# A change to a kernel

A Trainium2 kernel in raw Bass. Each change is traced through the code before it is run; then its result is given, and at the end why.

## The inputs

From the reference program:

~~~python
D_MODEL = 1024
BATCH = 1
SEQ = 512
DEPTH = 2
RMS_EPS = 1e-6
ROPE_THETA = 500000.0
HEAD_DIM = 64
ROPE_DIMS = HEAD_DIM // 4
Q_BLOCK = 128
NEG_INF = -1e30
MLSTM_HEADS = 4
MLSTM_HEAD_DIM = D_MODEL // 2 // MLSTM_HEADS
MLSTM_W = MLSTM_HEADS * MLSTM_HEAD_DIM
MLSTM_CHUNK = 64
CONV_WIDTH = 4
DIFF_HEADS = 4
DIFF_HEAD_DIM = D_MODEL // 2 // DIFF_HEADS // 2
DIFF_W = DIFF_HEADS * 2 * DIFF_HEAD_DIM
NSA_HEADS = D_MODEL // HEAD_DIM
NSA_KV_HEADS = 4
NSA_HEAD_DIM = HEAD_DIM
NSA_Q_W = NSA_HEADS * NSA_HEAD_DIM
NSA_KV_W = NSA_KV_HEADS * NSA_HEAD_DIM
CMP_BLOCK = 32
CMP_STRIDE = 16
CMP_HIDDEN = 256
SEL_BLOCK = 64
N_SEL = 6
N_LOCAL = 2
WINDOW = 256
NSA_Q_BLOCK = 32
FORCE_SCORE = 1e4
FFN_HIDDEN = -(-8 * D_MODEL // (3 * 256)) * 256
EVEN_SPLITS = (2 * MLSTM_W, MLSTM_W, MLSTM_W, MLSTM_HEADS, MLSTM_HEADS, DIFF_W, DIFF_W, DIFF_W)
ODD_SPLITS = (NSA_Q_W,) + (NSA_KV_W,) * 6 + (3 * NSA_HEADS,)
kernel_name = "hybrid_mlstm_diffattn_nsa_swiglu"
~~~

The reference program's inputs, by name, type and shape:

~~~text
x: float32 [1, 512, 1024]
l0_mix_norm: float32 [1024]
l0_w_in: float32 [1024, 3592]
l0_conv_w: float32 [4, 1024]
l0_b_igate: float32 [4]
l0_b_fgate: float32 [4]
l0_mlstm_norm: float32 [4, 128]
l0_lam_q1: float32 [64]
l0_lam_k1: float32 [64]
l0_lam_q2: float32 [64]
l0_lam_k2: float32 [64]
l0_diff_norm: float32 [4, 128]
l0_w_out: float32 [1024, 1024]
l0_ffn_norm: float32 [1024]
l0_w_gate: float32 [1024, 2816]
l0_w_up: float32 [1024, 2816]
l0_w_down: float32 [2816, 1024]
l1_mix_norm: float32 [1024]
l1_w_in: float32 [1024, 2608]
l1_cmp_pos_k: float32 [32, 64]
l1_cmp_w1_k: float32 [2048, 256]
l1_cmp_w2_k: float32 [256, 64]
l1_cmp_pos_v: float32 [32, 64]
l1_cmp_w1_v: float32 [2048, 256]
l1_cmp_w2_v: float32 [256, 64]
l1_b_gate: float32 [16, 3]
l1_w_out: float32 [1024, 1024]
l1_ffn_norm: float32 [1024]
l1_w_gate: float32 [1024, 2816]
l1_w_up: float32 [1024, 2816]
l1_w_down: float32 [2816, 1024]
final_norm: float32 [1024]
~~~

## The kernel

This version passes the check below. Parts that the changes do not touch are left out, as marked.

~~~python
from contextlib import ExitStack
import concourse.bass as bass
from concourse import mybir
ALU = mybir.AluOpType
ACT = mybir.ActivationFunctionType
AX = mybir.AxisListType
F32 = mybir.dt.float32
F32R = mybir.dt.float32r
P = 128
D = 1024
T = 512
KT = D // P
TT = T // P
# ... lines 14 to 16 left out
EPS = 1e-6
# ... lines 18 to 23 left out
LAM_INIT = 0.2
UNIT = HALF * P
VMW = 4 * (P + 1)
# ... lines 27 to 29 left out
C_CONV, C_MLN, C_DFN, C_POSK, C_POSV, PROWS = 40, 72, 76, 80, 96, 112
GAIN = [0, 8, 16, 24, 32]
K_IDENT, K_ONES, K_ROPEC, K_ROPES, K_CAUSAL, K_WIN = 0, 128, 256, 768, 1280, 1792
K_CADD, K_VIS, K_TRI, K_SEL, K_KLT, K_SA, K_SB, K_HALF, K_END = 2176, 2304, 2336, 2464, 2976, 3040, 3048, 3056, 3088
def shape_constants():
# ... lines 35 to 47 left out
    col = np.arange(P)
    c[:, K_CAUSAL + T - P:K_CAUSAL + T] = np.where(col[None, :] <= r[:, None], 0.0, -BIG)
# ... lines 50 to 52 left out
    for i in range(TT):
# ... lines 54 to 57 left out
    c[:, K_TRI:K_TRI + P] = r[:, None] <= col[None, :]
# ... lines 59 to 79 left out
AT = {unit: u for u, unit in enumerate(UNIT_LIST)}
FIRST = {name: AT[name, 0] for name, _ in UNIT_LIST}
WIDTH = {"IF": KT * 8, "GT": KT * 48, "DN0": UNIT, "DN1": UNIT}
def stage_of(u):
    return UNIT_LIST[u]
def loads_of(u):
# ... lines 86 to 92 stand in the diff
         + [("KC", 0), ("KC", 1), ("VC", 0), ("VC", 1), ("KS", 0), ("KS", 1), ("KW", 0), ("KW", 1)]
         + [("Q", m) for m in range(5)] + [("KCD", 0), ("Q", 5), ("Q", 6), ("Q", 7), ("GT", 0)]
         + [("VSW", i) for i in range(4)]
         + [("OC", k) for k in range(8)] + [("OB", k) for k in range(16)]
# ... lines 97 to 104 stand in the diff
        if kind in ("DN0", "DN1"):
            b, nxt = k % 2, 2
        elif kind in ("UP0", "UP1"):
            b, nxt = k % ABANKS, 0
        elif kind == "IF":
# ... lines 110 to 112 left out
        elif kind in ("QD", "KD", "QK", "O"):
# ... lines 114 to 124 left out
NSETS = TT * 2 * HEADS
# ... lines 126 to 146 left out
def tile_at(m, it=0, step=2):
    return slice(m * T, (m + 1) * T) if isinstance(it, int) else bass.ds(it * (step * T) + m * T, T)
def trunk(nc, A, consts, out):
    with ExitStack() as ctx:
# ... lines 151 to 157 left out
        def S(name):
            if name not in sems:
                sems[name] = ctx.enter_context(nc.semaphore(name))
            return sems[name]
        kc = place("shape_constants", K_END)
        par = place("feature_params", PROWS)
# ... lines 164 to 171 left out
        tmp = [place(f"work{s}", 516) for s in range(4)]
# ... lines 173 to 188 left out
        nmx = place("neg_max", 16)
        rsum = place("row_sum", 16)
# ... lines 191 to 196 left out
        def row(name, first, rows, dt=F32):
            return place(name, rows * T, dt, arena + 4 * first * T)
        qk = row("qk_m", 0, 8)
        vm = place("v_m", 4 * VMW, F32, arena + 4 * 8 * T)
        so = row("sig_o", 13, 4)
        qd = row("q_d", 17, 4)
# ... lines 203 to 208 stand in the diff
        osq = place("head_squares", P, F32, arena + 4 * (43 * T + 2 * P))
        mixh = [row("mix_high_m", 4, 4, F32R), row("mix_high_d", 21, 4, F32R)]
        mixl = [row("mix_low_m", 0, 4, F32R), row("mix_low_d", 17, 4, F32R)]
        xnat = row("x_rows", 29, 8)
        grow = row("gate_rows", 29, 8)
        prow = row("param_rows", 37, 1)
        lamv = row("lam_vectors", 38, 1)
        xsq = row("x_squares", 39, 2)
        ipre, fpre = row("i_pre", 41, 1)[0:4, :], row("f_pre", 42, 1)[0:4, :]
        Gh = row("ffn_high", 0, HT, F32R)
        Gl = row("ffn_low", HT, HT, F32R)
        qraw = row("q_raw", 0, 8)
        gpre = row("gate_pre", 31, 1)[0:48, :]
        selm = row("sel_mask", 0, 4)
        tk = row("topk_work", 4, 2)
        qrot = row("q_rot", 8, 8)
        ksd = row("k_sel_dup", 16, 4)
        kwd = row("k_win_dup", 20, 4)
        vsw = row("v_sel_win", 24, 4)
        oacc = row("o_rows", 28, 8)
        kvd = [row("k_cmp_dup", 28, 4), row("v_cmp_dup", 32, 4)]
        kph = row("cmp_in_high", 36, 4, F32R)
        kpl = row("cmp_in_low", 40, 4, F32R)
        sr = [row(f"score{s}", 36 + s if s < 3 else 6, 1) for s in range(4)]
        eT = [row(f"probs_T{s}", 39 + s if s < 3 else 7, 1) for s in range(4)]
        vcb = row("vc_blocks", 42, 2)
        vhid = [row(f"v_hidden{s}", 28 + s, 1) for s in range(2)]
        cT = [row(f"cmp_probs_T{i}", 36 + i, 1) for i in range(TT)]
        hrow = row("hidden_rows", 30, 1)
        hg = place("h_gained", KT * T, F32, y_at)
        orow = place("out_rows", KT * T, F32, y_at + 4 * KT * T)
        abank = [ctx.enter_context(nc.psum_tensor(f"acc{b}", [P, T], F32)) for b in range(ABANKS)]
        aux = ctx.enter_context(nc.psum_tensor("aux", [P, 4, T], F32))
        ident = kc[:, K_IDENT:K_IDENT + P]
        ones = kc[:, K_ONES:K_ONES + P]
        ropec, ropes = kc[:, K_ROPEC:K_ROPEC + T], kc[:, K_ROPES:K_ROPES + T]
        FIN = [[abank[2], abank[3]], [aux[:, 2, :], aux[:, 3, :]], [abank[1], aux[:, 1, :]], [abank[2], abank[3]]]
        TR = abank[2][:, 0:P]
        OUT = [abank[3][:, :], aux[:, 2, :]]
        def num(k):
            return (qk if k < 4 else qd)[:, (k % 4) * T:(k % 4 + 1) * T]
        def step(n):
            return (n // 16, n % 16 // 4, n % 4)
        def v_dst(name, i):
            if name == "VD":
                return vd[:, tcol(i)].rearrange("p (h n) -> p h n", n=P)
            return vm[:, i * VMW:(i + 1) * VMW].rearrange("p (h n) -> p h n", n=P + 1)[:, :, 0:P]
# ... lines 256 to 263 left out
        def ps(tile):
            b = BANK[tile][0]
            return abank[b] if b < ABANKS else aux[:, b - ABANKS, :]
        def col(m, n=P):
            return slice(m * n, (m + 1) * n)
        def tcol(m):
            return slice(m * T, (m + 1) * T)
        def bank_free(tile):
            return S(f"bank_free{BANK[tile][0]}")
        def wait_bank(eng, tile, it=0, per=0):
            n = BANK[tile][1]
            if n:
                eng.wait_ge(bank_free(tile), n + it * per)
        def wait_taken(eng, tile, it=0, per=0):
            eng.wait_ge(bank_free(tile), BANK[tile][1] + 1 + it * per)
# ... lines 279 to 325 left out
        def _(sp):
            sp.dma_start(kc[:, 0:256], consts[:, 0:256]).then_inc(S("ident_in"), 16)
# ... lines 328 to 368 left out
            sp.dma_start(kc[:, 256:K_END], consts[:, 256:K_END]).then_inc(S("consts_in"), 16)
# ... lines 370 to 379 left out
            sp.wait_ge(S("out_done"), 16 * TT)
        @block.tensor
        def _(pe):
# ... lines 383 to 388 left out
            def feature_unit(u, tile, y_ready=None, it=0, per=0, uses=0, mid=None):
# ... lines 390 to 392 left out
                for k in range(KT):
                    if y_ready:
                        pe.wait_ge(S(y_ready[0]), y_ready[1] + k)
                    mm = mm3(ps(tile)[:, :], wh[s][:, col(k)], wl[s][:, col(k)], yh[:, tcol(k)], yl[:, tcol(k)],
# ... lines 397 to 400 left out
            def token_unit(u, tiles, j, fresh=False):
                s = u % SPL
                unit_split(u)
                for i, tile in enumerate(tiles):
                    if j == 0:
                        wait_bank(pe, tile)
                    for kk in range(2):
# ... lines 408 to 411 left out
                        mm = mm3(ps(tile)[:, :], yh[:, y], yl[:, y], wh[s][:, tcol(kk)], wl[s][:, tcol(kk)],
                                 k == 0, k == KT - 1)
                mm.then_inc(S("unit_done"), 1)
            def narrow_unit(u, tile, n):
# ... lines 416 to 418 left out
                for k in range(KT):
                    mm = mm3(ps(tile)[0:n, :], wh[s][:, k * n:(k + 1) * n], wl[s][:, k * n:(k + 1) * n],
                             yh[:, tcol(k)], yl[:, tcol(k)], k == 0, k == KT - 1)
                mm.then_inc(S("unit_done"), 1)
            def norm_columns(n):
                pe.wait_ge(S("sq_sum"), 9 * n)
                for i in range(TT):
                    mm = pe.matmul(aux[:, 0, 2 * i:2 * i + 2], tmp[0][:, col(i)], ones[:, 0:2], start=True, stop=True)
                mm.then_inc(S("norm_cols"), 1)
            def norm_rows(n):
                pe.wait_ge(S("norm_diag"), n + 1)
                pe.matmul(aux[:, 1, :], ones, tmp[3][:, 0:T], start=True, stop=True).then_inc(S("norm_rows"), 1)
# ... lines 431 to 441 stand in the diff
                for q in range(4):
# ... lines 443 to 448 stand in the diff
                    norm_rows(0)
            narrow_unit(AT["IF", 0], ("IF", 0), 64)
            for j in range(4):
                token_unit(AT["VM", j], [("VM", i) for i in range(4)], j)
                if j == 2:
                    pe.wait_ge(S("gate_rows"), 7)
                    pe.wait_ge(S("consts_in"), 16)
                    for i in range(TT):
                        pe.transpose(aux[:, 0, 4 * i:4 * i + 4], grow[0:4, 3 * T + i * P:3 * T + (i + 1) * P],
                                     ident[0:4, 0:4])
                        mm = pe.transpose(aux[:, 0, 16 + 4 * i:20 + 4 * i],
                                          grow[0:4, 5 * T + i * P:5 * T + (i + 1) * P], ident[0:4, 0:4])
                    mm.then_inc(S("gate_cols"), 1)
                    for h in range(3):
                        pe.matmul(aux[:, 1 + h, :], kc[0:4, K_SEL + h * P:K_SEL + (h + 1) * P],
# ... lines 464 to 466 left out
            pe.matmul(aux[:, 0, :], kc[0:4, K_SEL + 3 * P:K_SEL + 4 * P],
                      grow[0:4, 6 * T:7 * T], start=True, stop=True).then_inc(S("negM_rows"), 1)
            def scores(n):
                m, h, i = step(n)
                if m == 0:
# ... lines 472 to 475 left out
                    else:
                        pe.wait_ge(S("d_max"), 2 * n)
# ... lines 478 to 481 left out
                else:
                    if i == 0:
                        pe.wait_ge(S("qk_done"), 2 * h + 2)
                    if n < 18:
                        pe.wait_ge(S("d_max"), 32)
                    else:
                        pe.wait_ge(S("m_weight"), n - 17)
                    for s in range(i + 1):
                        mm = pe.matmul(aux[:, n % 2, col(s)], qk[:, (4 + h) * T + s * P:(4 + h) * T + (s + 1) * P],
                                       qk[:, h * T + i * P:h * T + (i + 1) * P], start=True, stop=True)
                    mm.then_inc(S("m_scores"), 1)
            def probs_turn(n):
# ... lines 494 to 496 left out
                for s in range(n % 4 + 1):
                    mm = pe.transpose(aux[:, 3, col(s)], sn[2 * (n % 4)][:, col(s)], ident)
                mm.then_inc(S("d_turned"), 1)
            def values(n):
                m, h, i = step(n)
                if n == 0:
                    for k in range(TT):
                        wait_taken(pe, ("VD", k))
                if n == 16:
                    for k in range(TT):
# ... lines 507 to 511 left out
                    pe.wait_ge(S("d_probsT"), n + 1)
                else:
                    pe.wait_ge(S("m_weight"), n - 15)
                for s in range(i + 1):
                    if m == 0:
                        mm = pe.matmul(OUT[n % 2][:, 0:P], pT[n % 2][:, col(s)],
# ... lines 518 to 524 stand in the diff
                pe.wait_ge(S("o_scaled"), n + 1)
                if n:
                    pe.wait_ge(S("o_num"), n)
                pe.transpose(TR, osb[n % 2], ident).then_inc(S("o_turned"), 1)
            def burst(b):
                if b < 16:
# ... lines 531 to 545 left out
            def mixed_product(c, k, first, last):
                u, r = FIRST["WO0"] + c, tcol(k % 4)
                return mm3(ps(("WO0", c))[:, :], wh[u % SPL][:, col(k)], wl[u % SPL][:, col(k)],
# ... lines 549 to 765 left out
            def set_scores(n):
# ... lines 767 to 771 left out
                else:
                    pe.wait_ge(S("c_masked"), TT)
# ... lines 774 to 830 left out
        def _(act):
            def norm_y(n, m, it=0):
                act.activation(yh[:, tile_at(m, it)], hT[:, tile_at(m, it)], ACT.Copy,
                               scale=par[:, gain_at(n, m, it)]).then_inc(S("y_high"), 1)
# ... lines 835 to 841 left out
            def taken_scaled(dst, tile, i):
                act.activation(dst, ps(tile)[:, :], ACT.Copy, scale=rcol[:, i:i + 1]).then_inc(bank_free(tile), 1)
            for n, name in enumerate(("l0_mix_norm", "l0_ffn_norm", "l1_mix_norm", "l1_ffn_norm", "final_norm")):
                act.dma_start(prow[8 * n:8 * n + 8, 0:P], A[name].rearrange("(m p) -> m p", p=P))\
                   .then_inc(S("params_in"), 16)
            act.dma_start(prow[C_CONV:C_MLN, 0:P], A["l0_conv_w"].rearrange("j (m p) -> (j m) p", p=P))\
               .then_inc(S("params_in"), 16)
            act.dma_start(prow[C_MLN:C_DFN, 0:P], A["l0_mlstm_norm"]).then_inc(S("params_in"), 16)
            act.dma_start(prow[C_DFN:C_POSK, 0:P], A["l0_diff_norm"]).then_inc(S("params_in"), 16)
            act.dma_start(prow[C_POSK:C_POSV, 0:P], A["l1_cmp_pos_k"].rearrange("(c l) d -> c (l d)", l=2))\
               .then_inc(S("params_in"), 16)
            act.dma_start(prow[C_POSV:PROWS, 0:P], A["l1_cmp_pos_v"].rearrange("(c l) d -> c (l d)", l=2))\
               .then_inc(S("params_in"), 16)
            for i in range(TT):
                act.wait_ge(S("x_turned"), 2 * i + 2)
                b = 2 * i + 1
                act.activation(hT.rearrange("p (m t) -> p m t", t=T)[:, 4:8, col(i)],
                               ps(("X", b))[:, :].rearrange("p (m t) -> p m t", t=P), ACT.Copy)\
                   .then_inc(bank_free(("X", b)), 1)
            for b in range(8):
                wait_taken(act, ("X", b))
            act.wait_ge(S("par_ready"), 1)
# ... lines 864 to 879 left out
            def post(u):
                name, j = stage_of(u)
                if name in ("VM", "VD") and j == 3:
                    wait_unit(act, u)
                    for i in (0, 2):
                        act.activation(v_dst(name, i), ps((name, i))[:, :].rearrange("p (h n) -> p h n", n=P), ACT.Copy,
                                       scale=rcol[:, i:i + 1]).then_inc(bank_free((name, i)), 1)
                    if name == "VM":
                        act.wait_ge(S("negM_rows"), 4)
                        act.activation(nmb[:, tcol(3)], aux[:, 0, :], ACT.Copy).then_inc(S("negM_taken"), 1)
                elif name == "IF":
# ... lines 891 to 893 left out
                    act.activation(grow[0:4, 0:T], grow[0:4, 0:T], ACT.Exp, scale=-1.0).then_inc(S("f_soft"), 1)
                    act.wait_ge(S("f_soft"), 2)
                    act.activation(grow[0:4, 0:T], grow[0:4, 0:T], ACT.Ln, bias=1.0).then_inc(S("f_soft"), 1)
                elif name == "VM" and j == 1:
                    act.wait_ge(S("lam_sums"), 2)
                    act.activation(lame, lams, ACT.Exp).then_inc(S("lam_exps"), 1)
                elif name == "VM" and j == 2:
                    act.wait_ge(S("u_col"), 1)
                    act.activation(em2col, aux[:, 0, 16:32], ACT.Exp, scale=2.0).then_inc(S("exp_negm"), 1)
                    for h in range(3):
                        act.wait_ge(S("negM_rows"), h + 1)
                        act.activation(nmb[:, tcol(h)], aux[:, 1 + h, :], ACT.Copy).then_inc(S("negM_taken"), 1)
# ... lines 906 to 926 left out
                elif name in ("Q", "KS", "KW", "VC"):
# ... lines 928 to 932 left out
                    if (name, j) == ("Q", 4):
                        act.wait_ge(S("kc_product"), 1)
                        act.activation(kcd, ps(("KCD", 0))[:, 0:P], ACT.Copy).then_inc(bank_free(("KCD", 0)), 1)
# ... lines 936 to 981 left out
            def cmp_high(e):
# ... lines 983 to 988 left out
                act.activation(kph[:, c * CCOLS:(c + 1) * CCOLS].rearrange("p (g n) -> p g n", n=NCMP),
                               cmp_view(v, c), ACT.Identity,
                               bias=par[:, C_POSK + e:C_POSK + e + 1]).then_inc(S("cmp_high"), 1)
            def ffn_post(layer, t, c, it=0):
                n, per = HT * layer + t, 2
                if c == 0:
                    wait_taken(act, (f"UP{layer}", 2 * t), it, 1)
                    act.activation(tmp[2 * (t % 2)][:, 0:T], tmp[2 * (t % 2)][:, 0:T], ACT.Silu)\
                       .then_inc(S("silu"), 1)
                else:
                    act.wait_ge(S("ffn_prod"), n + 1 + it * per)
                    act.wait_ge(S("par_ready"), 1)
                    act.activation(Gh[:, tile_at(t, it, 2)], tmp[2 * (t % 2) + 1][:, 0:T], ACT.Copy)\
                       .then_inc(S("ffn_high"), 1)
            def down_post(layer, m, it=0):
                n = 2 + 2 * layer
                wait_taken(act, (f"DN{layer}", m), it, 1)
                act.wait_ge(S("par_ready"), 1)
                if n < 4:
                    norm_y(n, m, it)
                else:
                    act.activation(hg[:, tile_at(m, it)], hT[:, tile_at(m, it)], ACT.Copy,
                                   scale=par[:, gain_at(n, m, it)]).then_inc(S("gained"), 1)
# ... lines 1012 to 1027 left out
                    split_high(act, FIRST[f"DN{layer}"] + SPL + c)
                    if c % 2 and (layer, c) != (1, 15):
                        down_post(layer, c // 2)
            for u in range(SPL, SLOT0):
                split_high(act, u + SPL)
                post(u)
# ... lines 1034 to 1048 stand in the diff
                if n >= 2:
                    act.wait_ge(S("o_sum"), n - 1)
                act.activation(pT[n % 2][:, 0:w], aux[:, 3, 0:w], ACT.Copy).then_inc(S("d_probsT"), 1)
            def head_square(n):
                act.wait_ge(S("o_sum"), n + 1)
                if n:
                    act.wait_ge(S("o_sq"), n)
                act.activation(osq, OUT[n % 2][:, 0:P], ACT.Square, scale=(P * EPS) ** -0.5,
                               accum_out=hss[:, n:n + 1]).then_inc(S("o_sq"), 1)
            def head_scaled(n):
# ... lines 1059 to 1061 left out
                act.activation(osb[n % 2], OUT[n % 2][:, 0:P], ACT.Copy, scale=hrc[:, n:n + 1])\
                   .then_inc(S("o_scaled"), 1)
            def work(b):
                if 2 <= b < 18:
                    take_probs_T(b - 2)
                if 3 <= b < 35:
# ... lines 1068 to 1075 stand in the diff
                   .then_inc(S("mix_high"), 1)
            def silu(q):
                m = q // 2 + 4 * (q % 2)
                act.wait_ge(S("conv"), 3 * (q + 1))
                act.activation(qk[:, tcol(m)], tmp[2 + q % 2][:, 0:T], ACT.Silu).then_inc(S("qk_done"), 1)
            for s in range(SLOTS):
# ... lines 1082 to 1099 stand in the diff
                    head_high(4 + h)
                if s >= 17:
                    act.wait_ge(S("head_gated"), s - 16)
                    head_high(s - 17)
                if s >= 2:
                    work(2 * s - 3)
            act.wait_ge(S("o_num"), 31)
            head_high(3, slice(0, 3 * P))
            act.wait_ge(S("o_num"), 32)
# ... lines 1109 to 1118 left out
            for n in range(0, NSETS + 4, 2):
                for m in (n, n + 1):
# ... lines 1121 to 1127 left out
                    act.activation(sr[m % 4][:, 0:w], sr[m % 4][:, 0:w], ACT.Exp, scale=-1.0,
                                   bias=nmx[:, m % 16:m % 16 + 1], accum_out=rsum[:, m % 16:m % 16 + 1])\
                       .then_inc(S("s_exp"), 1)
                for m in (n - 4, n - 3):
                    if m >= 0 and on_act(m):
                        if m == 0:
                            act.wait_ge(S("c_sum"), 2 * TT)
                        take_probs(act, m)
            for q in range(8):
                i, half = TT - 1 - q // 2, q % 2
                act.wait_ge(S("rows_turned"), q + 1)
                act.activation(yh.rearrange("p (m t) -> p m t", t=T)[:, 4 * half:4 * half + 4, col(i)],
# ... lines 1140 to 1146 left out
            for h in range(2):
# ... lines 1148 to 1153 left out
                act.activation(hg[:, tokens], hT[:, tokens], ACT.Copy, scale=par[:, gain_at(4, 7)])\
                   .then_inc(S("half_gained"), 1)
                act.wait_ge(S("out_scale"), h + 1)
                for i in (2 * h, 2 * h + 1):
                    act.wait_ge(S("fin_high"), i + 1)
                    act.activation(orow[:, i * D + T:i * D + 2 * T], FIN[i][1][:, :], ACT.Copy,
                                   scale=rcol[:, i:i + 1]).then_inc(S("out_high"), 1)
        @block.vector
        def _(dve):
            def norm_low(n, m, it=0, step=1):
                dve.wait_ge(S("y_high"), 8 * n + m + 1 + it * 2)
                dve.scalar_tensor_tensor(out=yl[:, tile_at(m, it, 2)], in0=hT[:, tile_at(m, it, 2)],
                                         scalar=par[:, gain_at(n, m, it)],
                                         in1=yh[:, tile_at(m, it, 2)].bitcast(F32),
                                         op0=ALU.mult, op1=ALU.subtract).then_inc(S("y_low"), 1)
            def mean_square(n):
                if n == 0:
                    dve.wait_ge(S("x_sq"), TT)
# ... lines 1172 to 1175 left out
                dve.tensor_scalar(msq, src, 1.0 / D, EPS, ALU.mult, ALU.add).then_inc(S("msq"), 1)
            def norm_diag(n):
                dve.wait_ge(S("rcol"), n + 1)
                dve.tensor_tensor(tmp[3][:, 0:T].rearrange("p (i t) -> p i t", t=P),
                                  ident.unsqueeze(1).to_broadcast([P, TT, P]),
                                  rcol.unsqueeze(2).to_broadcast([P, TT, P]), ALU.mult).then_inc(S("norm_diag"), 1)
            def take(dst, tile, it=0, per=0, lo=0, hi=P, cols=slice(0, T)):
                return dve.tensor_tensor(dst, ps(tile)[lo:hi, cols], rinv[lo:hi, cols], ALU.mult)
            dve.wait_ge(S("ident_in"), 16)
# ... lines 1185 to 1200 stand in the diff
            for m in range(2, 4):
                norm_low(0, m)
            split_low(dve, 1)
            for m in range(4, KT):
                norm_low(0, m)
# ... lines 1206 to 1211 left out
            def lam_sums():
                for k in range(2):
                    a = lamv[:, 128 * k:128 * k + 64]
                    dve.tensor_tensor_reduce(a, a, lamv[:, 128 * k + 64:128 * k + 128], 1.0, 0.0, ALU.mult, ALU.add,
                                             lams[:, k:k + 1]).then_inc(S("lam_sums"), 1)
            def lam_full():
                dve.wait_ge(S("lam_exps"), 1)
                dve.tensor_scalar(neglam[:, 0:1], lame[:, 1:2], lame[:, 0:1], -LAM_INIT, ALU.subtract, ALU.add)\
# ... lines 1220 to 1222 left out
            def post(u):
# ... lines 1224 to 1227 left out
                elif name == "IF":
# ... lines 1229 to 1231 left out
                    dve.tensor_tensor(fpre, ps(("IF", 0))[32:36, :], rinv[32:36, :], ALU.mult)\
                       .then_inc(bank_free(("IF", 0)), 1)
# ... lines 1234 to 1239 left out
                elif name in ("VM", "VD") and j == 3:
                    wait_unit(dve, u)
                    for i in (1, 3):
                        dve.tensor_scalar(v_dst(name, i), ps((name, i))[:, :].rearrange("p (h n) -> p h n", n=P),
                                          rcol[:, i:i + 1], None, ALU.mult).then_inc(bank_free((name, i)), 1)
                elif name == "VSW":
                    if j == 0:
                        dve.wait_ge(S("gates_turned"), 1)
                        dve.tensor_tensor(gates.rearrange("p (i n) -> p i n", n=48),
                                          aux[:, 2, 0:192].rearrange("p (i n) -> p i n", n=48),
                                          bgate.unsqueeze(1).to_broadcast([P, TT, 48]), ALU.add)\
# ... lines 1251 to 1265 left out
                elif name in ("KS", "KW"):
# ... lines 1267 to 1271 left out
                    take(tmp[r % 2][:, 0:T], (name, j)).then_inc(bank_free((name, j)), 1)
# ... lines 1273 to 1276 left out
                elif name == "Q":
                    wait_unit(dve, u)
                    r = 12 + j
                    take(qraw[:, tcol(j)], ("Q", j)).then_inc(bank_free(("Q", j)), 1)
# ... lines 1281 to 1288 left out
                elif name in ("KC", "VC"):
# ... lines 1290 to 1301 left out
                    o.then_inc(bank_free((name, j)), 1)
                    for e in cmp_entries((name, j)):
                        cmp_low(e)
                elif name == "GT":
                    wait_unit(dve, u)
                    take(gpre, ("GT", 0), hi=48).then_inc(bank_free(("GT", 0)), 1)
# ... lines 1308 to 1312 left out
                elif name in ("WO0", "WO1"):
                    wait_unit(dve, u)
                    dve.tensor_tensor(hT[:, tcol(j)], ps((name, j))[:, :], hT[:, tcol(j)], ALU.add)\
                       .then_inc(bank_free((name, j)), 1)
# ... lines 1317 to 1328 left out
            def token_take(u, dst):
                wait_unit(dve, u)
                name, _ = stage_of(u)
                for i in (1, 3):
                    dve.tensor_scalar(dst[:, tcol(i)], ps((name, i))[:, :], rcol[:, i:i + 1], None, ALU.mult)\
                       .then_inc(bank_free((name, i)), 1)
            def cmp_shift(i):
# ... lines 1336 to 1344 left out
                dve.tensor_reduce(nmx, x3, AX.X, ALU.max).then_inc(S("c_max"), 1)
# ... lines 1346 to 1348 left out
            def cmp_probs(i):
                x3 = tmp[i % 2][:, 0:T].rearrange("p (h n) -> p h n", n=CPAD)
                dve.wait_ge(S("c_exp"), i + 1)
                dve.tensor_reduce(rsum, x3, AX.X, ALU.add).then_inc(S("c_rsum"), 1)
                dve.wait_ge(S("c_rsum"), i + 1)
                dve.reciprocal(coef, rsum).then_inc(S("c_coef"), 1)
                if i == 0:
                    dve.tensor_tensor(x3, x3, kc[:, K_VIS:K_VIS + CPAD].unsqueeze(1).to_broadcast([P, 16, CPAD]),
                                      ALU.mult).then_inc(S("c_cut"), 1)
# ... lines 1358 to 1369 left out
            def gate_rows():
# ... lines 1371 to 1377 left out
                dve.tensor_tensor_scan(g[2], g[7], g[1], 0.0, ALU.mult, ALU.add).then_inc(s, 1)
# ... lines 1379 to 1384 left out
                dve.scalar_tensor_tensor(out=g[5], in0=g[2], scalar=-1.0, in1=g[4],
                                         op0=ALU.mult, op1=ALU.subtract).then_inc(s, 1)
                dve.tensor_scalar(g[6], g[4], -1.0, None, ALU.mult).then_inc(s, 1)
            def ffn_post(layer, t, c, it=0):
# ... lines 1389 to 1391 left out
                if c == 0:
                    if t >= 2:
                        dve.wait_ge(S("ffn_prod"), n - 1 + it * 2)
                    take(tmp[2 * (t % 2)][:, 0:T], tile).then_inc(bank_free(tile), 1)
                    if t >= 1:
                        ffn_low(layer, t - 1, it)
                else:
                    take(tmp[2 * (t % 2) + 1][:, 0:T], tile).then_inc(bank_free(tile), 1)
# ... lines 1400 to 1403 left out
            def down_post(layer, m, it=0):
                wait_unit(dve, FIRST[f"DN{layer}"] + 2 * m + 1, it, 4)
                tile = (f"DN{layer}", m)
                dve.tensor_tensor(hT[:, tile_at(m, it, 2)], ps(tile)[:, :], hT[:, tile_at(m, it, 2)], ALU.add)\
                   .then_inc(bank_free(tile), 1)
# ... lines 1409 to 1440 left out
            def head_mean(n):
                m, h, i = step(n)
                dve.wait_ge(S("o_sq"), n + 1)
                if m == 0:
                    r0 = rsum[:, 2 * (n % 8):2 * (n % 8) + 1]
                    dve.scalar_tensor_tensor(out=hss[:, n:n + 1], in0=r0, scalar=r0, in1=hss[:, n:n + 1],
                                             op0=ALU.mult, op1=ALU.add).then_inc(S("o_mean"), 1)
                else:
                    den, d2 = OUT[n % 2][:, P:P + 1], densq[:, n % 4:n % 4 + 1]
                    dve.tensor_copy(d2, den).then_inc(S("o_den"), 1)
                    dve.wait_ge(S("o_den"), 2 * (n - 16) + 1)
                    dve.tensor_scalar(d2, d2, d2, em2col[:, 4 * i + h:4 * i + h + 1], ALU.mult, ALU.max)\
# ... lines 1453 to 1455 left out
            def diff_max(n):
                w = (n % 4 + 1) * P
                if n >= 4:
                    dve.wait_ge(S("d_turned"), n - 3)
                for j in range(2):
                    s, c = 2 * (n % 4) + j, 2 * (n % 8) + j
                    dve.wait_ge(S("d_scores"), 2 * n + j + 1)
                    dve.tensor_tensor_reduce(sn[s][:, 0:w], aux[:, j, 0:w], kc[:, K_CAUSAL + T - w:K_CAUSAL + T],
                                             -(HD ** -0.5), BIG, ALU.add, ALU.min, nmx[:, c:c + 1])\
                       .then_inc(S("d_max"), 1)
            def diff_mix(n):
                w, c = (n % 4 + 1) * P, 2 * (n % 8)
                a, b = sn[2 * (n % 4)][:, 0:w], sn[2 * (n % 4) + 1][:, 0:w]
                s = S("d_scale")
                dve.wait_ge(S("d_exp"), 2 * n + 2)
                dve.reciprocal(coef[:, c:c + 1], rsum[:, c + 1:c + 2]).then_inc(s, 1)
                dve.wait_ge(s, 2 * n + 1)
                dve.tensor_scalar(coef[:, c + 1:c + 2], coef[:, c:c + 1], rsum[:, c:c + 1], neglam[:, 0:1],
                                  ALU.mult, ALU.mult).then_inc(s, 1)
                dve.wait_ge(s, 2 * n + 2)
# ... lines 1476 to 1488 stand in the diff
                k = h if m else 4 + h
                gain = par[:, C_MLN + k:C_MLN + k + 1]
                dve.wait_ge(S("o_turned"), n + 1)
                if k == 3:
                    dve.wait_ge(S("sig_o"), 1)
                    dve.scalar_tensor_tensor(out=num(k)[:, col(i)], in0=TR, scalar=gain,
                                             in1=so[:, 3 * T + i * P:3 * T + (i + 1) * P],
                                             op0=ALU.mult, op1=ALU.mult).then_inc(S("o_num"), 1)
                else:
                    dve.tensor_scalar(num(k)[:, col(i)], TR, gain, None, ALU.mult).then_inc(S("o_num"), 1)
            def work(b):
                if b < 16:
                    diff_max(b)
                elif 17 <= b < 33:
                    weigh(b - 1)
                if 5 <= b < 37:
                    head_num(b - 5)
                if 1 <= b < 17:
                    diff_mix(b - 1)
            def head_low(k, turn, cols=slice(0, T)):
                h = k % 4
                r = slice(h * T + cols.start, h * T + cols.stop)
                dve.wait_ge(S("mix_high"), turn + 1)
                dve.tensor_tensor(mixl[k // 4][:, r], num(k)[:, cols], mixh[k // 4][:, r].bitcast(F32), ALU.subtract)\
                   .then_inc(S("mix_low"), 1)
            for s in range(SLOTS):
# ... lines 1515 to 1520 left out
                if name in ("QD", "KD"):
                    if s >= 2:
                        dve.wait_ge(S("rope_done"), 3 * (s - 1))
                    take(tmp[s % 2][:, 0:T], (name, j)).then_inc(bank_free((name, j)), 1)
                    wait_taken(dve, (name, j))
                    rope_swap(s, tmp[s % 2][:, 0:T])
                elif name == "QK":
# ... lines 1528 to 1531 left out
                    take(tmp[q % 2][:, 3:3 + T], (name, j)).then_inc(bank_free((name, j)), 1)
                else:
                    take(so[:, tcol(j)], (name, j)).then_inc(bank_free((name, j)), 1)
                if e >= 0:
                    work(e)
                split_low(dve, u + SPL)
                if name == "QK":
# ... lines 1539 to 1542 left out
                    for k in (2, 1, 0):
                        if k < 2:
                            dve.wait_ge(S("conv"), 3 * q + 2 - k)
                        dve.scalar_tensor_tensor(out=acc, in0=tmp[q % 2][:, k:k + T],
                                                 scalar=par[:, C_CONV + 8 * k + j:C_CONV + 8 * k + j + 1], in1=acc,
                                                 op0=ALU.mult, op1=ALU.add).then_inc(S("conv"), 1)
# ... lines 1549 to 1555 stand in the diff
                    work(e + 1)
            head_low(3, 7, slice(0, 3 * P))
            work(2 * SLOTS - 4)
            head_low(3, 8, slice(3 * P, T))
            for u in range(FIRST["WO0"], FIRST["UP0"]):
                if u < FIRST["UP0"] - 1:
# ... lines 1562 to 1570 left out
            def select_step(k):
# ... lines 1572 to 1581 left out
                if k == 0:
                    dve.tensor_reduce(ph.rearrange("p (g n) -> p g n", n=CPAD),
                                      tmp[1][:, 0:T].rearrange("p (g h n) -> p g n h", h=4, n=CPAD), AX.X, ALU.add)\
                       .then_inc(s, 1)
                elif k == 1:
                    dve.tensor_reduce(imp, j4[:, :, 0:3], AX.X, ALU.add).then_inc(s, 1)
                elif k == 2:
                    dve.scalar_tensor_tensor(out=imp, in0=j4[:, :, 3], scalar=0.5, in1=imp, op0=ALU.mult, op1=ALU.add)\
                       .then_inc(s, 1)
                elif k == 3:
                    dve.scalar_tensor_tensor(out=i8, in0=ph.rearrange("p (g j r) -> p g j r", j=8, r=4)[:, :, 0:7, 3],
                                             scalar=0.5, in1=i8, op0=ALU.mult, op1=ALU.add).then_inc(s, 1)
                elif k == 4:
                    dve.tensor_tensor(s3, imp.rearrange("p (g j) -> p g j", j=8),
                                      kc[:, K_SA:K_SA + 8].unsqueeze(1).to_broadcast([P, 4, 8]), ALU.mult)\
                       .then_inc(s, 1)
                elif k == 5:
                    dve.tensor_tensor(s3, s3, kc[:, K_SB:K_SB + 8].unsqueeze(1).to_broadcast([P, 4, 8]), ALU.add)\
# ... lines 1600 to 1606 left out
                elif k == 8:
                    dve.tensor_tensor(eq.rearrange("p (g m) -> p g m", m=64), eq.rearrange("p (g m) -> p g m", m=64),
                                      kc[:, K_KLT:K_KLT + 64].unsqueeze(1).to_broadcast([P, 4, 64]), ALU.mult)\
# ... lines 1610 to 1612 left out
                elif k == 10:
                    dve.tensor_reduce(rank, gt.rearrange("p (b k) -> p b k", k=8), AX.X, ALU.add).then_inc(s, 1)
                elif k == 11:
                    dve.tensor_scalar(selb, rank, NSEL - 0.5, -BIG, ALU.is_ge, ALU.mult).then_inc(s, 1)
# ... lines 1617 to 1622 left out
            def cmp_out(i):
                dve.wait_ge(S("gates"), 1)
                for half in range(2):
# ... lines 1626 to 1628 left out
                    dve.tensor_tensor(oacc[:, i * D + half * T:i * D + (half + 1) * T].rearrange("p (h d) -> p h d", d=HD),
                                      ps(tile)[:, :].rearrange("p (h d) -> p h d", d=HD),
                                      g.unsqueeze(2).to_broadcast([P, 8, HD]), ALU.mult).then_inc(bank_free(tile), 1)
            cmp_out(0)
            cmp_out(1)
            def set_max(n):
# ... lines 1635 to 1647 left out
                dve.tensor_tensor_reduce(sr[n % 4][:, 0:w], aux[:, n % 2, 0:w], mask, -(HD ** -0.5), BIG,
                                         ALU.add, ALU.min, nmx[:, n % 16:n % 16 + 1]).then_inc(S("s_max"), 1)
            def batch_out(b):
# ... lines 1651 to 1654 left out
                dve.reciprocal(coef[:, c:c + 8], rsum[:, c:c + 8]).then_inc(S("s_recip"), 1)
# ... lines 1656 to 1661 left out
                dve.tensor_tensor(tmp[b % 2][:, 0:T].rearrange("p (h d) -> p h d", d=HD),
                                  ps(tile)[:, :].rearrange("p (h d) -> p h d", d=HD),
                                  coef[:, c:c + 8].unsqueeze(2).to_broadcast([P, 8, HD]), ALU.mult)\
                   .then_inc(bank_free(tile), 1)
# ... lines 1666 to 1691 left out
            for h in range(2):
# ... lines 1693 to 1697 left out
                dve.tensor_scalar(msq[:, 2 * h:2 * h + 2],
                                  aux[:, 0, 4 * h:4 * h + 4].rearrange("p (i w) -> p i w", w=2)[:, :, 0],
                                  1.0 / D, EPS, ALU.mult, ALU.add).then_inc(S("msq"), 1)
# ... lines 1701 to 1706 left out
        def _(pool):
            pool.memset(neghalf, -0.5).then_inc(S("half_ready"), 1)
            pool.wait_ge(S("half_ready"), 1)
            pool.memset(vm.rearrange("p (s n) -> p s n", n=P + 1)[:, :, P:P + 1], 1.0).then_inc(S("ones_in"), 1)
# ... lines 1711 to 1717 left out
            for hc in range(2):
# ... lines 1719 to 1721 left out
                pool.dma_start(w2v[:, col(hc, HD)], A["l1_cmp_w2_v"][hc * P:(hc + 1) * P, :])\
# ... lines 1723 to 1726 left out
            def rope(r, src, dst):
# ... lines 1728 to 1730 left out
                pool.tensor_tensor(a, src, ropec, ALU.mult).then_inc(s, 1)
                pool.tensor_tensor(b, b, ropes, ALU.mult).then_inc(s, 1)
# ... lines 1733 to 1743 left out
            def ffn(layer):
                rms(1 + 2 * layer)
                def product(t, it=0):
                    pool.wait_ge(S("silu"), HT * layer + t + 1 + it * 2)
                    wait_taken(pool, (f"UP{layer}", 2 * t + 1), it, 1)
                    up = tmp[2 * (t % 2) + 1][:, 0:T]
                    pool.tensor_tensor(up, tmp[2 * (t % 2)][:, 0:T], up, ALU.mult).then_inc(S("ffn_prod"), 1)
# ... lines 1751 to 1757 left out
                with pool.Fori(0, KT // 2 - layer) as it:
                    sum_square(n, 0, it)
                    sum_square(n, 1, it)
                if layer == 1:
                    sum_square(n, 6)
# ... lines 1763 to 1792 stand in the diff
                if s >= 2:
# ... lines 1794 to 1804 stand in the diff
            for m in range(KT):
                sum_square(1, m)
            ffn(0)
            rms(2)
            for r in range(8, 12):
                rope(r, tmp[r % 2][:, 0:T], tmp[r % 2][:, 0:T])
            for j in range(8):
                if j < 2:
                    pool.wait_ge(S("dup_done"), 3 + j)
                rope(12 + j, qraw[:, tcol(j)], qrot[:, tcol(j)])
# ... lines 1815 to 1851 left out
~~~

## The check

Each version is built for the chip and then run in the instruction-level simulator with its race detector on. The run must end, and the outputs must be finite and agree with the reference within bounds. A version can fail by a data race, a semaphore race, a deadlock, NaN or inf, wrong values, a read of memory that it has not written, or a refusal by the build. The simulator fills memory that was never written with NaN and refuses most reads of bytes that still belong to an earlier tile.

## Change 1, to the kernel above

~~~diff
--- before.py
+++ after.py
@@ -86,7 +86,7 @@
     return 2 if stage_of(u)[0] == "VSW" else 1
 def loads_in_slot(u):
     return sum(loads_of(v) for v in range(u % RAW, u + 1, RAW))
-TILES = ([("X", b) for b in range(4)] + [("PAR", 0)] + [("X", b) for b in range(4, 8)]
+TILES = ([("X", b) for b in range(8)] + [("PAR", 0)]
          + [("VD", i) for i in range(4)] + [("IF", 0)] + [("VM", i) for i in range(4)]
          + [unit for unit in L0_UNITS if unit[0] in ("QD", "KD", "QK", "O")]
          + [("WO0", m) for m in range(8)] + [("UP0", t) for t in range(2 * HT)] + [("DN0", m) for m in range(8)]
@@ -97,8 +97,9 @@
          + [("WO1", m) for m in range(8)] + [("UP1", t) for t in range(2 * HT)] + [("DN1", m) for m in range(8)])
 SLOTS = 20
 SLOT0 = AT["QD", 0]
-def score_at(n):
-    return n + (n >= 16)
+DECAY_AT = (9, 17, 21, 25)
+def block_at(i):
+    return i * (i + 1) // 2 * P
 def plan_banks():
     bank, used, nxt, turn = {}, [0] * 8, 0, 0
     for kind, k in TILES:
@@ -203,6 +204,7 @@
         kd = row("k_d", 21, 4)
         vd = row("v_d", 25, 4)
         sn = [row(f"step{s}", 29 + s, 1) for s in range(8)]
+        decay = [row("decay0", 13, 3), row("decay1", 29, 3)]
         nmb = row("neg_m_rows", 37, 4)
         pT = [row(f"diff_probs_T{s}", 41 + s, 1) for s in range(2)]
         osb = [place(f"head_rows{s}", P, F32, arena + 4 * (43 * T + s * P)) for s in range(2)]
@@ -431,11 +433,6 @@
             pe.wait_ge(S("ident_in"), 16)
             for b in range(8):
                 i, half = b // 2, b % 2
-                if b == 4:
-                    pe.wait_ge(S("params_in"), 160)
-                    wait_bank(pe, ("PAR", 0))
-                    pe.transpose(ps(("PAR", 0))[:, 0:PROWS], prow[0:PROWS, 0:P], ident[0:PROWS, 0:PROWS])\
-                      .then_inc(S("par_turned"), 1)
                 if half == 0:
                     pe.wait_ge(S(f"x_in{i}"), 16)
                 wait_bank(pe, ("X", b))
@@ -443,6 +440,10 @@
                     m = 4 * half + q
                     mm = pe.transpose(ps(("X", b))[:, col(q)], xnat[:, i * D + m * P:i * D + (m + 1) * P], ident)
                 mm.then_inc(S("x_turned"), 1)
+            pe.wait_ge(S("params_in"), 160)
+            wait_bank(pe, ("PAR", 0))
+            pe.transpose(ps(("PAR", 0))[:, 0:PROWS], prow[0:PROWS, 0:P], ident[0:PROWS, 0:PROWS])\
+              .then_inc(S("par_turned"), 1)
             for j in range(4):
                 token_unit(AT["VD", j], [("VD", i) for i in range(4)], j, True)
                 if j == 2:
@@ -518,7 +519,7 @@
                                        vd[:, s * T + h * P:s * T + (h + 1) * P], start=(s == 0), stop=(s == i))
                     else:
                         v = s * VMW + h * (P + 1)
-                        mm = pe.matmul(OUT[n % 2][:, 0:P + 1], sn[2 * (n % 4) + 1][:, col(s)], vm[:, v:v + P + 1],
+                        mm = pe.matmul(OUT[n % 2][:, 0:P + 1], sn[4 + n % 4][:, col(s)], vm[:, v:v + P + 1],
                                        start=(s == 0), stop=(s == i))
                 mm.then_inc(S("o_sum"), 1)
             def head_turn(n):
@@ -1034,15 +1035,15 @@
             def exponentials(n):
                 m, h, i = step(n)
                 w = (i + 1) * P
-                if m == 0:
-                    for j in range(2):
-                        s, c = 2 * (n % 4) + j, 2 * (n % 8) + j
-                        act.wait_ge(S("d_max"), 2 * n + j + 1)
-                        act.activation(sn[s][:, 0:w], sn[s][:, 0:w], ACT.Exp, scale=-1.0, bias=nmx[:, c:c + 1],
-                                       accum_out=rsum[:, c:c + 1]).then_inc(S("d_exp"), 1)
-                else:
-                    act.wait_ge(S("m_log"), n - 15)
-                    act.activation(sn[2 * (n % 4)][:, 0:w], sn[2 * (n % 4)][:, 0:w], ACT.Exp).then_inc(S("m_exp"), 1)
+                for j in range(2):
+                    s, c = 2 * (n % 4) + j, 2 * (n % 8) + j
+                    act.wait_ge(S("d_max"), 2 * n + j + 1)
+                    act.activation(sn[s][:, 0:w], sn[s][:, 0:w], ACT.Exp, scale=-1.0, bias=nmx[:, c:c + 1],
+                                   accum_out=rsum[:, c:c + 1]).then_inc(S("d_exp"), 1)
+            def decay_exp(h):
+                act.wait_ge(S("m_log"), h + 1)
+                d = decay[h % 2][:, 0:block_at(4)]
+                act.activation(d, d, ACT.Exp).then_inc(S("m_exp"), 1)
             def take_probs_T(n):
                 w = (n % 4 + 1) * P
                 act.wait_ge(S("d_turned"), n + 1)
@@ -1068,8 +1069,10 @@
                     head_square(b - 3)
                 if 4 <= b < 36:
                     head_scaled(b - 4)
-                if b < 32:
+                if b < 16:
                     exponentials(b)
+                if b - 3 in DECAY_AT:
+                    decay_exp(DECAY_AT.index(b - 3))
             def head_high(k, cols=slice(0, T)):
                 h = k % 4
                 act.activation(mixh[k // 4][:, h * T + cols.start:h * T + cols.stop], num(k)[:, cols], ACT.Copy)\
@@ -1082,18 +1085,22 @@
                 u = SLOT0 + s
                 name, j = UNIT_LIST[u]
                 split_high(act, u + SPL)
-                if 9 <= s <= 16:
-                    silu(s - 9)
+                if s == 10:
+                    silu(0)
                 if name == "QK":
                     q = s - 8
                     wait_taken(act, (name, j))
+                    if q >= 2:
+                        act.wait_ge(S("qk_done"), q - 1)
                     act.activation(tmp[2 + q % 2][:, 0:T], tmp[q % 2][:, 3:3 + T], ACT.Copy,
                                    scale=par[:, C_CONV + 24 + j:C_CONV + 25 + j]).then_inc(S("conv_first"), 1)
+                if s >= 2:
+                    work(2 * s - 4)
+                if 10 <= s <= 16:
+                    silu(s - 9)
                 if name == "O":
                     wait_taken(act, (name, j))
                     act.activation(so[:, tcol(j)], so[:, tcol(j)], ACT.Sigmoid).then_inc(S("sig_o"), 1)
-                if s >= 2:
-                    work(2 * s - 4)
                 if s in (6, 8, 10, 12):
                     h = (s - 6) // 2
                     act.wait_ge(S("o_num"), 4 * h + 4)
@@ -1185,16 +1192,15 @@
             dve.memset(hid, 0.0).then_inc(S("pads"), 1)
             for b in range(0, 8, 2):
                 i = b // 2
-                if b == 4:
-                    dve.wait_ge(S("par_turned"), 1)
-                    dve.tensor_copy(par, ps(("PAR", 0))[:, 0:PROWS]).then_inc(bank_free(("PAR", 0)), 1)
-                    wait_taken(dve, ("PAR", 0))
-                    dve.tensor_scalar(par[:, C_MLN:C_DFN], par[:, C_MLN:C_DFN], EPS ** -0.5, None, ALU.mult)
-                    dve.tensor_scalar(par[:, C_DFN:C_POSK], par[:, C_DFN:C_POSK], (1.0 - LAM_INIT) * EPS ** -0.5, None,
-                                      ALU.mult).then_inc(S("par_ready"), 1)
                 dve.wait_ge(S("x_turned"), b + 1)
                 dve.tensor_copy(hT.rearrange("p (m t) -> p m t", t=T)[:, 0:4, col(i)],
                                 ps(("X", b))[:, :].rearrange("p (m t) -> p m t", t=P)).then_inc(bank_free(("X", b)), 1)
+            dve.wait_ge(S("par_turned"), 1)
+            dve.tensor_copy(par, ps(("PAR", 0))[:, 0:PROWS]).then_inc(bank_free(("PAR", 0)), 1)
+            wait_taken(dve, ("PAR", 0))
+            dve.tensor_scalar(par[:, C_MLN:C_DFN], par[:, C_MLN:C_DFN], EPS ** -0.5, None, ALU.mult)
+            dve.tensor_scalar(par[:, C_DFN:C_POSK], par[:, C_DFN:C_POSK], (1.0 - LAM_INIT) * EPS ** -0.5, None,
+                              ALU.mult).then_inc(S("par_ready"), 1)
             for m in range(2):
                 norm_low(0, m)
             split_low(dve, 0)
@@ -1476,13 +1482,16 @@
                 dve.scalar_tensor_tensor(out=a, in0=b, scalar=coef[:, c + 1:c + 2], in1=a,
                                          op0=ALU.mult, op1=ALU.add).then_inc(S("d_mix"), 1)
             def weigh(n):
-                w = (n % 4 + 1) * P
+                m, h, i = step(n)
+                w = (i + 1) * P
                 dve.wait_ge(S("m_scores"), n - 15)
-                dve.wait_ge(S("m_cut"), n - 15)
+                dve.wait_ge(S("m_cut"), h + 1)
                 if n >= 20:
                     dve.wait_ge(S("o_sum"), n - 3)
-                dve.scalar_tensor_tensor(out=sn[2 * (n % 4) + 1][:, 0:w], in0=aux[:, n % 2, 0:w],
-                                         scalar=float(P) ** -0.5, in1=sn[2 * (n % 4)][:, 0:w],
+                else:
+                    dve.wait_ge(S("d_turned"), 16)
+                dve.scalar_tensor_tensor(out=sn[4 + n % 4][:, 0:w], in0=aux[:, n % 2, 0:w],
+                                         scalar=float(P) ** -0.5, in1=decay[h % 2][:, block_at(i):block_at(i) + w],
                                          op0=ALU.mult, op1=ALU.mult).then_inc(S("m_weight"), 1)
             def head_num(n):
                 m, h, i = step(n)
@@ -1549,7 +1558,10 @@
                 if s in (7, 9, 11, 13):
                     head_low(4 + (s - 7) // 2, (s - 7) // 2)
                 if s >= 17:
-                    head_low(s - 17, s - 13)
+                    h = s - 17
+                    dve.wait_ge(S("sig_o"), h + 2)
+                    dve.tensor_tensor(num(h), num(h), so[:, tcol(h)], ALU.mult).then_inc(S("head_gated"), 1)
+                    head_low(h, 4 + h)
                 if e >= 0:
                     if 4 <= e + 1 < 36:
                         head_mean(e - 3)
@@ -1763,30 +1775,39 @@
             def head_power(n):
                 pool.wait_ge(S("o_mean"), n + 1)
                 pool.tensor_tensor(hrc[:, n:n + 1], hss[:, n:n + 1], neghalf[:, 0:1], ALU.pow).then_inc(S("o_rms"), 1)
-            def decay_log(n):
-                m, h, i = step(n)
-                a = sn[2 * (n % 4)]
-                if n == 16:
+            def decay_log(h, i):
+                d = decay[h % 2]
+                if h == 0:
                     pool.wait_ge(S("negM_taken"), 4)
-                if n < 20:
-                    pool.wait_ge(S("d_turned"), n - 3)
+                elif h == 1:
+                    pool.wait_ge(S("d_turned"), 14)
                 else:
-                    pool.wait_ge(S("m_weight"), n - 19)
+                    pool.wait_ge(S("m_weight"), 4 * h - 4)
                 for s in range(i + 1):
-                    o = pool.tensor_scalar(a[:, col(s)], nmb[:, h * T + i * P:h * T + (i + 1) * P],
+                    o = pool.tensor_scalar(d[:, block_at(i) + s * P:block_at(i) + (s + 1) * P],
+                                           nmb[:, h * T + i * P:h * T + (i + 1) * P],
                                            ucol[:, 4 * s + h:4 * s + h + 1], 0.0, ALU.add, ALU.min)
-                o.then_inc(S("m_log"), 1)
-            def decay_cut(n):
-                d = sn[2 * (n % 4)][:, col(n % 4)]
-                pool.wait_ge(S("m_exp"), n - 15)
-                pool.tensor_tensor(d, d, kc[:, K_TRI:K_TRI + P], ALU.mult).then_inc(S("m_cut"), 1)
+                if i == 3:
+                    o.then_inc(S("m_log"), 1)
+            def decay_cut(h):
+                pool.wait_ge(S("m_exp"), h + 1)
+                for i in range(TT):
+                    d = decay[h % 2][:, block_at(i) + i * P:block_at(i + 1)]
+                    o = pool.tensor_tensor(d, d, kc[:, K_TRI:K_TRI + P], ALU.mult)
+                o.then_inc(S("m_cut"), 1)
             def work(b):
                 if 4 <= b < 36:
                     head_power(b - 4)
-                if 16 <= b < 32:
-                    decay_cut(b)
-                if 15 <= b < 31:
-                    decay_log(b + 1)
+                for h in range(4):
+                    if b == DECAY_AT[h]:
+                        decay_log(h, 0)
+                        decay_log(h, 1)
+                    if b == DECAY_AT[h] + 1:
+                        decay_log(h, 2)
+                    if b == DECAY_AT[h] + 2:
+                        decay_log(h, 3)
+                    if b == DECAY_AT[h] + 3:
+                        decay_cut(h)
             rms(0)
             pool.wait_ge(S("consts_in"), 16)
             for s in range(SLOTS):
@@ -1794,11 +1815,6 @@
                     work(2 * s - 4)
                 if s < 8:
                     rope(s, tmp[s % 2][:, 0:T], (kd if s % 2 else qd)[:, tcol(s // 2)])
-                if s >= 17:
-                    h = s - 17
-                    pool.wait_ge(S("sig_o"), h + 2)
-                    pool.wait_ge(S("o_num"), 20 + 4 * h)
-                    pool.tensor_tensor(num(h), num(h), so[:, tcol(h)], ALU.mult).then_inc(S("head_gated"), 1)
                 if s >= 2:
                     work(2 * s - 3)
             clear_sum(1)
~~~

### Trace

1. The hunks in order.
 - `TILES`: ("PAR", 0) now follows X 4..7, which shifts bank numbers and counts.
 - `score_at` removed; `DECAY_AT` and `block_at` added.
 - `decay` added: rows 13..15 and rows 29..31.
 - PE: the PAR transpose moves after all X transposes.
 - `values`: reads `sn[4 + n % 4]`.
 - ACT: `exponentials` handles only diff steps; `decay_exp(h)` makes one Exp per head.
 - ACT slots: silu moves, a `qk_done` wait is added, and `work(2 * s - 4)` precedes the later silu and the sigmoid.
 - DVE: par work moves after the X copies.
 - `weigh`: new output, operand and waits.
 - DVE gains the sig_o product and `head_gated`; Pool loses them.
 - Pool: `decay_log(h, i)` and `decay_cut(h)` on a new schedule.

2. PAR move. Does anything read `par` early? ACT waits `par_ready` 1 after its X copies. DVE's `norm_low` waits `y_high`, which follows that wait in ACT's stream. PE no longer needs `params_in` before X 4, and the ten parameter DMAs are issued at the start of ACT's queue. Each tile still has `wait_bank`, with counts computed from `TILES`. Nine tiles precede VD in both versions. The branch of `plan_banks` for X is left out, but both count and wait come from `BANK`. `norm_columns` writes `aux[:, 0]` after `sq_sum` 0, which needs all of hT, hence every X tile taken. No wait was lost.

3. Sizes. `block_at(4)` = 4*5/2*128 = 1280 floats, within 1536. The blocks start at 0, 128, 384 and 768. The diagonal slice for i=3 is 768+384=1152 to `block_at(4)` = 1280. `weigh` for i reads `block_at(i)` to +w, with key block s at +s*128, matching `aux[:, n%2, col(s)]`. `decay_log` uses `ucol` of s and `nmb` of i, as before. Values agree.

4. decay1 covers sn[0], sn[1] and half of sn[2]. Who last used them? Step 12 uses sn[0] and sn[1]; step 13 uses sn[2] and sn[3]. Pool at b=17 waits `d_turned` 14, meaning step 13 is turned. Each turn follows diff_mix, which follows both exponentials. Steps 14 and 15 use sn[4..7]. That closes it.

5. sn[4..7] as weights. Step 16 waits `d_turned` 16, so step 15 is turned; steps 17..19 follow on the same queue. From n=20, `o_sum` n-3 means values(n-4) is complete, the reader of that slot. `values` reads after `m_weight` n-15. No remaining overlap with decay1, whose 1280 floats end inside row 31, while sn[4] is row 33.

6. decay0 is on rows 13..15, and `so = row("sig_o", 13, 4)` is on rows 13..16. Is a decay still live when so is written? The O slots are 16..19. Head 3 waits `sig_o` 1 and head h waits h+2, so the order is 3, 0, 1, 2. Slot 16 writes row 16, not decay0. Slot 17 writes row 13. With e = 2s-4, slot 16 runs work(28) and work(29), and work(28) contains weigh(27), the last reader for h=2. The take in slot 17 comes after it on DVE, behind that slot's `wait_unit`. ACT and Pool writes for h=2 precede `m_cut` 3, which weigh(24) waited for. vm ends at 8*512+2064 = 6160 floats, below row 13 at 6656. The alias holds.

7. Reuse of decay. h=0: log at b=9,10,11; exp and cut at b=12. weigh(16) at b=17 waits `m_cut` 1. h=1: 17..19, cut 20; weigh(20) at b=21. h=2 at b=21 waits `m_weight` 4, meaning weigh(19) at b=20. h=3 at b=25 waits `m_weight` 8, meaning weigh(23) at b=24; cut 28; weigh(28) at b=29. `m_log` is on the last Pool op of i=3. Earlier ops precede it on each Q7 in FIFO order, and each core works on its own partitions, so no cross-core read arises. Off-diagonal Exp results reach DVE through `m_exp`, then `m_cut`.

8. Deadlock around these. Pool cut(0) at b=12 needs ACT decay_exp(0) at b=12. Before it ACT needs head_scaled(8), hence `o_rms` from head_power(8), which Pool issues before the cut. At b=20, head_power(16) needs head_mean(16), which needs head_square(16) at ACT b=19. No cycle there.
 The new wait `d_turned` 16 in weigh(16), DVE b=17, needs `d_mix` 16 from diff_mix(15) at b=16, issued earlier. The burst body is left out; a trouble would need PE to put before probs_turn(15) something needing weigh(16) or head_num(12). scores(16) and scores(17) wait only `d_max` 32 and `qk_done` 2; scores(18) first needs `m_weight` 1. head_turn(12) needs `o_num` 12, from head_num(11) at b=16. Nothing printed closes a cycle.

9. ACT silu order. s=8, 9 copy q=0, 1 into tmp[2], tmp[3]. At s=10 silu(0) runs first, then copy q=2 waits `qk_done` 1, then work(16), then silu(1). s=11: copy q=3 waits `qk_done` 2, already issued. s=15: q=7 waits 6, and silu(5) was at s=14. s=16: silu(7). Each silu(q) waits `conv` 3(q+1) from DVE slot q+8, earlier. PE scores for head h need `qk_done` 2h+2: 2 after work(16), 4 after work(20), 6 after work(24), 8 after work(28). Their weights are at b=17, 21, 25, 29. Each silu precedes the odd work in its slot. This fits if the scores are issued in those bursts; that placement is in left-out lines.

10. Gating on DVE. At s=17 it waits `sig_o` 2; ACT's sigmoid in slot 17 needs only this slot's take, issued earlier, and work(30). Is num(0) complete, with the `o_num` wait gone? head_num(25) in work(30) waited `o_turned` 26, and PE's head_turn(25) waited `o_num` 25, above 20. For s=18, head_num(27) gives at least 27, above 24; for s=19, head_num(29) gives 29, above 28. So the read-after-write on DVE is covered by semaphores, not by queue order. ACT then waits `head_gated` s-16, runs head_high, and head_low waits `mix_high` 5+h after the gate is issued. The count is right: turns 0..3 were the diff heads. No cycle, and both SBUF inputs start at partition 0.

11. The name `score_at`: no printed line uses it; whether a left-out line does is not shown.

12. Weighing: no fault is found in the printed lines. The riskiest new access is decay0 beneath `so`, closed by the O order implied by `dve.wait_ge(S("sig_o"), h + 2)` and by weigh(27) in slot 16. What risk is left is the hidden burst order against the later silus and the `d_turned` 16 wait. The forecast is a pass.

Verdict before the run: it passes the check (chance of passing: 80 in 100).

### Result

The version passed the check. It also gave the right result on a Trainium2 chip.

## Why change 1 passed

A near version failed with a data race:

~~~text
RaceCondition: Single-core race (core 0)
READ(work2_65) without proper synchronization with prior op WRITE(work2_65) which is Activation instruction #139, but this READ is only synchronized with Activation instructions through #135.
Prior Instruction I-5712 : ACT Activation wait:S[bank_free1]>=9 out=[dt.float32@work2_65_set:[[516, 128], [1, 512]]] in=[dt.float32@work0_63_set+3:[[516, 128], [1, 512]], 0, dt.float32@feature_params_50_set+65:[[112, 128], [1, 1]], 0] func=ActivationFunctionType.Copy  update:S[conv_first]++1
[cut]
~~~

From that version to this one:

~~~diff
--- before.py
+++ after.py
@@ -1086,13 +1086,15 @@
                 name, j = UNIT_LIST[u]
                 split_high(act, u + SPL)
+                if s == 10:
+                    silu(0)
                 if name == "QK":
                     q = s - 8
                     wait_taken(act, (name, j))
+                    if q >= 2:
+                        act.wait_ge(S("qk_done"), q - 1)
                     act.activation(tmp[2 + q % 2][:, 0:T], tmp[q % 2][:, 3:3 + T], ACT.Copy,
                                    scale=par[:, C_CONV + 24 + j:C_CONV + 25 + j]).then_inc(S("conv_first"), 1)
                 if s >= 2:
                     work(2 * s - 4)
-                if s == 10:
-                    silu(0)
                 if 10 <= s <= 16:
                     silu(s - 9)
~~~

The change delays the silus. Tap products for even q go to tmp[2], for odd q to tmp[3], through `tmp[2 + q % 2]`. So silu(q) must read its buffer before the copy of q+2 overwrites it. The easiest place to break is slot 10, where q=2 copies into tmp[2] while silu(0) has not yet run. `if s == 10:` with `silu(0)` stands ahead of that copy, and `act.wait_ge(S("qk_done"), q - 1)` holds the copy until silu(0) has finished. For later q, silu(q) is issued in slot q+9 and the overwriting copy in slot q+10, with the same wait.

The near version copied q=2 first and called silu(0) afterwards. The message names that copy: input work0, output work2, and feature_params offset 65 = C_CONV+24+j with j=1. The reader is not identified; it is likely silu(0), whose `conv` wait of 3 covers only the older q=0 work. It would also have read q=2's data.

In the starting kernel every silu(q) was already issued in slot q+9, a slot ahead of the copy of q+2.

The deciding rule is that the last reader of a reused buffer is issued, and known to be complete, before its next write. The message shows the fault when it is not; the repair also adds a semaphore wait between the two.

The trace in hindsight. The forecast was right. Step 9 decided it: it walked slot 10 as "silu(0) runs first, then copy q=2 waits `qk_done` 1". It named tmp[2] and tmp[3] as the targets of q=0 and q=1 but did not say that the copy of q=2 overwrites tmp[2], and step 12 ranked decay0 beneath `so` as riskiest instead.

Step 2 is false in "`norm_columns` writes `aux[:, 0]` after `sq_sum` 0, which needs all of hT": the wait is `9 * n`, which is 0 for n=0 and holds at once. Nor does the printed start of PE's stream call `norm_columns(0)`: it calls only `norm_rows(0)`, which writes `aux[:, 1, :]` after `norm_diag` 1. The printed wait on x squares is DVE's `x_sq` of TT in `mean_square`.

Steps 8 and 9 rested on the left-out burst body, and step 11 on unseen uses of `score_at`. The pass settles those doubts for this version.

To carry over. When a change delays a reader of an alternating work buffer, list for each trip the next write to the same buffer, and check that the read is issued first and that a semaphore wait holds the write until it completes.
